# A change to a kernel

A Trainium2 kernel in Tile. Each change is traced through the code before it is run; then its result is given, and at the end why.

## The inputs

From the reference program:

~~~python
D_MODEL = 2048
BATCH = 1
SEQ = 256
DEPTH = 2
CHUNK = 64
EPS = 1e-6
D_POOL = D_MODEL // 2
POOL_WINDOWS = (2, 4, 8, 16)
N_POOL_GROUPS = len(POOL_WINDOWS)
POOL_GROUP = D_POOL // N_POOL_GROUPS
D_CONV = D_MODEL // 2
CONV_K = 31
D_AB_IN = D_POOL + 2 * D_CONV
D_SHORT = D_MODEL
SHORT_K = 3
D_FF = 4 * D_MODEL
N_EVEN = (DEPTH + 1) // 2
N_ODD = DEPTH // 2
DEPTH_2 = 1
N_ATT_HEADS = 8
HEAD_DIM = 128
ATT_WIDTH = N_ATT_HEADS * HEAD_DIM
MOBA_BLOCK = 256
MOBA_TOPK = 3
Q_CHUNK = 128
N_SGU_GROUPS = 8
SGU_GROUP_DIM = 128
SGU_WIDTH = N_SGU_GROUPS * SGU_GROUP_DIM
SGU_CHUNK = 128
IN_SPLITS = (ATT_WIDTH, ATT_WIDTH, ATT_WIDTH, ATT_WIDTH,
             SGU_WIDTH, SGU_WIDTH, SGU_WIDTH,
             D_MODEL, D_MODEL)
IN_WIDTH = 4 * ATT_WIDTH + 3 * SGU_WIDTH + 2 * D_MODEL
NEG_INF = -1e30
_drawn_inputs = setup_inputs
def setup_inputs(seed=0):
    out = dict(first_inputs(seed))
    for name, value in second_inputs(seed + 1).items():
        if name != "x":
            out[name + "_2"] = value
    return out
def setup_inputs(seed=0):
    import zlib
    import numpy as np
    out = dict(_drawn_inputs(seed))
    spreads = {}
    factors = {'ffn_pre_g': 2.84,
     'ffn_post_g': 3.299,
     'conv_ln_g': 4.443,
     'conv_ln_b': 5.141,
     'norm_g_2': 8.0,
     'q_norm_g_2': 30.011,
     'k_norm_g_2': 30.722,
     'sgu_norm_g_2': 27.69,
     'b_spatial_2': 5.959}
    for name, (base, spread) in spreads.items():
        noise = np.random.default_rng([zlib.crc32(name.encode()), seed]).standard_normal(out[name].shape)
        drawn = base * np.exp(spread * noise) if base else spread * noise
        out[name] = __import__('jax').numpy.asarray(drawn.astype(out[name].dtype))
    for name, factor in factors.items():
        out[name] = (out[name] * factor).astype(out[name].dtype)
    return out
~~~

## The kernel

This version passes the check below. Parts that the changes do not touch are left out, as marked.

~~~python
from collections import deque
import numpy as np
import concourse.bacc as bacc
import concourse.bass as bass
import concourse.tile as tile
from concourse import mybir
from concourse.bass_utils import run_bass_kernel_spmd
F32 = mybir.dt.float32
F32R = mybir.dt.float32r
AF = mybir.ActivationFunctionType
ALU = mybir.AluOpType
AX = mybir.AxisListType
P = 128
S = 256
D = 2048
KT = D // P
HALF = 1024
EPS = 1e-6
TAPS = 31
NB = 6
NRAW = 4
NTMP = 10
WINDOWS = (2, 4, 8, 16)
NEG = -1e30
def stream():
# ... lines 26 to 34 stand in the diff
        def f1(c):
            fm(f"w1_{l}", [c * 8 + i for i in range(8)], grouped=(c == 0))
        def f2(c):
            out.extend(("w2", f"w2_{l}", c, d) for d in range(16))
        f1(0)
        for c in range(1, 8):
# ... lines 41 to 47 stand in the diff
    ffn(0)
    fm("sc_in", [b * 16 + j for j in range(16) for b in (1, 2, 0)], grouped=True)
    fm("sc_out", list(range(16)), grouped=True)
    ffn(1)
    for blk in (0, 2, 1, 3, 4, 5, 10, 11):
        out.extend(("as", "in2", blk, i) for i in range(8))
    fm("in2", [32 + j for j in range(8)])
    fm("in2", [24 + j for j in range(8)])
    fm("in2", [48 + j for j in range(8)])
# ... lines 57 to 64 left out
for _n, _c in (("mix_pre", 32), ("mix_post", 32), ("ffn_pre", 32), ("ffn_post", 32),
               ("pool_scale", 8), ("conv_w", 8 * TAPS), ("conv_b", 8), ("ln_g", 8),
               ("ln_b", 8), ("sc_w", 48), ("norm2", 16)):
    _vec(_n, _c)
NV = sum(v[1] for v in VEC.values())
class Body:
    def __init__(self, tc, aps):
        self.tc, self.nc, self.a = tc, tc.nc, aps
        self.seq = stream()
# ... lines 74 to 85 stand in the diff
            self.loaded += 1
    def prep(self, upto):
# ... lines 88 to 108 stand in the diff
            f()
    def take(self, key, n=1):
        for i in range(n):
            assert self.seq[self.cur + i][0] == key[0] and self.seq[self.cur + i][1] == key[1], (
                key, self.seq[self.cur + i])
# ... lines 114 to 116 left out
        self.prep(self.cur + NB)
# ... lines 118 to 121 left out
        got = [self.halves.pop(self.cur + i) for i in range(n)]
        self.cur += n
        return got
    def mm(self, ps, wt, i, xs, k, first, last, wide=True):
        h, l = wt[0][:, i * P:(i + 1) * P], wt[1][:, i * P:(i + 1) * P]
        te = self.nc.tensor
        if wide:
            te.matmul(ps[:, 0:512], h, xs[:, k, 0:512], start=first, stop=False)
            te.matmul(ps[:, 256:512], l, xs[:, k, 0:256], start=False, stop=last)
        else:
            te.matmul(ps[:, 0:256], h, xs[:, k, 0:256], start=first, stop=False)
            te.matmul(ps[:, 0:256], h, xs[:, k, 256:512], start=False, stop=False)
            te.matmul(ps[:, 0:256], l, xs[:, k, 0:256], start=False, stop=last)
    def bank(self, name="ps"):
        return self.psp.tile([P, 512], F32, name=name, tag="ps")
    def unit(self, key, xs, evac, wide=True, nh=2, k0=0):
        got = self.take(key, nh)
        ps = self.bank()
        n = nh * 8
        for k in range(n):
            self.mm(ps, got[k // 8], k % 8, xs, k0 + k, k == 0, k == n - 1, wide)
        self.pending.append(lambda: evac(ps))
# ... lines 144 to 162 stand in the diff
        ps = [self.bank() for _ in range(2)]
        te = self.nc.tensor
        for i in range(8):
            h, l = self.take(key)[0]
            for e in range(2):
                k = 2 * i + e
                if fill:
                    fill(k)
                wh, wl = h[:, e * 512:(e + 1) * 512], l[:, e * 512:(e + 1) * 512]
                for b in range(2):
                    xh = xs[:, k, b * P:(b + 1) * P]
                    xl = xs[:, k, 256 + b * P:256 + (b + 1) * P]
# ... lines 175 to 180 stand in the diff
    def small(self, n, name="sm"):
        return self.sp.tile([P, n], F32, name=name, tag=f"sm{n}", bufs={1: 2, 2: 14, 8: 16, 16: 6}[n])
    def v(self, name, i, n=1):
        o = VEC[name][0]
        return self.vec[:, o + i:o + i + n]
    def add_halves(self, out, ps):
        t = self.tmp("half")
        self.nc.scalar.activation(t, ps[:, 0:256], AF.Copy)
        self.nc.vector.tensor_tensor(out, ps[:, 256:512], t, ALU.add)
    def split(self, hi, lo, src):
        self.nc.scalar.activation(hi, src, AF.Copy)
        self.late.append(lambda: self.nc.vector.tensor_tensor(lo, src, hi.bitcast(F32), ALU.subtract))
    def stat(self, acc, src, k):
        if k == 0:
            self.nc.scalar.activation(acc, src, AF.Square)
        else:
            q = self.tmp("sq")
            self.nc.scalar.activation(q, src, AF.Square)
            self.nc.vector.tensor_tensor(acc, acc, q, ALU.add)
    def token_sums(self, tiles):
        ps = self.bank("ssq")
        n = len(tiles)
        for i, t in enumerate(tiles):
            for b in range(2):
                self.nc.tensor.matmul(ps[:, b:b + 1], t[:, b * P:(b + 1) * P], self.cst["ones"][:, 0:1],
                                      start=i == 0 and b == 0, stop=i == n - 1 and b == 1)
        return ps[:, 0:2]
    def rsqrt(self, ssq, n, w, name="rs", pool_tile=None):
        ve = self.nc.vector
        a, y, t = self.small(w), self.small(w), self.small(w)
        out = pool_tile if pool_tile is not None else self.small(w, name)
        ve.tensor_scalar(a, ssq, 1.0 / n, EPS, ALU.mult, ALU.add)
        self.nc.scalar.activation(t, a, AF.Sqrt)
        ve.reciprocal(y, t)
        u = self.small(w)
        ve.tensor_tensor(u, y, y, ALU.mult)
        w2 = self.small(w)
        ve.scalar_tensor_tensor(w2, u, -0.5, a, ALU.mult, ALU.mult)
        ve.scalar_tensor_tensor(out, w2, 1.5, y, ALU.add, ALU.mult)
        return out
    def bcast(self, col):
        dg = self.tmp("diag")
        for b in range(2):
            self.nc.vector.tensor_scalar(dg[:, b * P:(b + 1) * P], self.cst["ident"], col[:, b:b + 1], None, ALU.mult)
        ps = self.bank("bc")
        self.nc.tensor.matmul(ps[:, 0:256], self.cst["ones"], dg, start=True, stop=True)
        return ps[:, 0:256]
    def warm(self, func):
        d = self.small(1, "warm")
        self.nc.scalar.activation(d, self.cst["ones"][:, 0:1], func)
    def fill_plain(self, g):
        def fill(k):
            hi, lo = self.xs[:, k, 0:256], self.xs[:, k, 256:512]
            self.nc.scalar.activation(hi, self.x[:, k], AF.Copy, scale=g[:, k:k + 1])
# ... lines 235 to 249 stand in the diff
            for k in range(KT):
                self.stat(acc, self.x[:, k], k)
        def h1():
            ssq = self.token_sums([acc])
            self.rsqrt(ssq, D, 2, pool_tile=self.rcol)
        def h2():
            ps = self.bcast(self.rcol)
            self.nc.scalar.activation(self.rbc, ps, AF.Copy)
            self.hold = False
        nop = [lambda: None] * gap
        self.hooks.extend([h0] + nop + [h1] + nop + [h2])
    def post_rms(self, tiles, fold=None):
        ssq = self.token_sums(tiles)
        ve = self.nc.vector
        if fold is None:
            return self.rsqrt(ssq, D, 2)
        f2 = self.small(2)
        ve.tensor_tensor(f2, fold, fold, ALU.mult)
        s2 = self.small(2)
        ve.tensor_tensor(s2, ssq, f2, ALU.mult)
        y = self.rsqrt(s2, D, 2)
# ... lines 271 to 284 stand in the diff
        self.late.append(lambda: self.nc.vector.tensor_tensor(self.acc, self.acc, q, ALU.add))
        if d == KT - 3:
            self.warm(AF.Sqrt)
    def end_phase(self, fold=None):
        self.flush()
        self.run_late()
        return self.bcast(self.post_rms([self.acc, self.sq_last], fold))
    def mixer0(self):
# ... lines 293 to 327 stand in the diff
                return f
            def ev_g(j):
                def f(ps):
                    t = st["v", j]
                    s, sg = self.tmp("gs"), self.tmp("sig")
                    ve.tensor_tensor(s, ps[:, 0:256], self.rbc, ALU.mult)
                    sc.activation(sg, s, AF.Sigmoid)
                    self.late.append(lambda: ve.tensor_tensor(t[:, TAPS - 1:], t[:, TAPS - 1:], sg, ALU.mult))
                    self.bg.append(lambda: tap0(j, t))
                    self.bg.extend([lambda k=k: tap(j, t, k) for k in range(1, TAPS)])
                    self.bg.append(lambda: total(j))
                    if j == 7:
                        self.bg.extend(norm)
                return f
# ... lines 342 to 349 left out
            def total(j):
                if j == 0:
                    st["ln"] = self.lnp.tile([P, 512], F32, name="ln")
                te.matmul(st["ln"][:, 0:256], self.cst["ones"], cv[:, j], start=j == 0, stop=j == 7)
            def center(j):
                ve.scalar_tensor_tensor(cv[:, j], st["ln"][:, 0:256], -1.0 / 1024, cv[:, j], ALU.mult, ALU.add)
# ... lines 356 to 369 left out
            def ln_bc():
                st["rb"] = self.accp.tile([P, S], F32, name="lnr", tag="lnr")
                sc.activation(st["rb"], self.bcast(st["rs"]), AF.Copy)
                self.warm(AF.Silu)
                return 2
            def act(j):
                t, y = self.tmp("ln"), self.tmp("ys")
                ve.tensor_tensor(t, cv[:, j], st["rb"], ALU.mult)
                sc.activation(y, t, AF.Silu, bias=self.v("ln_b", j), scale=self.v("ln_g", j))
                self.split(xs[:, 8 + j, 0:256], xs[:, 8 + j, 256:512], y)
                return 2
            norm = [lambda: center(0)]
# ... lines 382 to 395 stand in the diff
                ve.tensor_scalar(t, ps[:, 0:256], self.v("pool_scale", i), None, ALU.mult)
                self.split(xs[:, i, 0:256], xs[:, i, 256:512], t)
            for g in range(4):
                for e in range(2):
                    ps = self.bank()
                    for k in range(2):
                        i = g * 4 + e * 2 + k
                        self.mm(ps, got[i // 8], i % 8, xp, 2 * g + k, k == 0, k == 1, wide=False)
                    self.pending.append(lambda i=2 * g + e, ps=ps: ev_pool(i, ps))
                self.flush()
            self.run_late()
            def ev_a(d):
                return lambda ps: sc.activation(m[:, d], ps[:, 0:256], AF.Copy)
# ... lines 409 to 417 stand in the diff
                self.bg.popleft()()
                if len(self.late) > 1:
                    self.run_late()
            self.run_late()
            self.rate = 1
            for d in range(16):
                self.unit(("fm", "ab_out"), xs, ev_b(d), wide=False, nh=1, k0=8)
            return self.end_phase()
    def ffn(self, l, rps):
        nc, m = self.nc, self.m
        ve, sc = nc.vector, nc.scalar
        with self.tc.tile_pool(name=f"ffn{l}", bufs=2) as p:
            hid = {}
            def ev1(c, i):
# ... lines 432 to 442 stand in the diff
                    self.unit(("fm", f"w1_{l}"), self.xs, ev1(c, i))
            def ev2(c, d):
                def f(ps):
                    if c == 0:
                        sc.activation(m[:, d], ps[:, 0:256], AF.Copy)
                    else:
# ... lines 449 to 463 stand in the diff
            f2(7)
            return self.end_phase()
# ... lines 466 to 518 stand in the diff
        nc, tc, m, xs, cst = self.nc, self.tc, self.m, self.xs, self.cst
        ve, sc, te = nc.vector, nc.scalar, nc.tensor
        att, su = m[:, 0:8], m[:, 8:16]
        ss8 = lambda: self.small(8)
        scale = 128.0 ** -0.5
        st = {}
        pb = tc.tile_pool(name="b2", bufs=1)
        p0 = pb.__enter__()
        vb = p0.tile([P, 2, 1024], F32, name="vb")
        with tc.tile_pool(name="att", bufs=2) as p:
            qk = {w: p.tile([P, 8, S], F32, name=w, bufs=1) for w in "qk"}
            v = p.tile([P, 2, 1024], F32, name="v", bufs=1)
            def ev_qk(w, c):
                def f(ps):
# ... lines 533 to 546 stand in the diff
                                ve.scalar_tensor_tensor(sl, sl, rs[:, 4 * b + h:4 * b + h + 1], cst["g" + w],
                                                        ALU.mult, ALU.mult)
                        return 1
                    def turn(b):
                        pt = self.bank("tr")
                        for h in range(4):
                            te.transpose(pt[:, h * P:(h + 1) * P], t[b][:, h * P:(h + 1) * P], cst["ident"])
# ... lines 554 to 560 stand in the diff
                    for b in range(2):
                        sc.activation(dst[:, b, c * 512:(c + 1) * 512], ps[b], AF.Copy,
                                      scale=self.rcol[:, b:b + 1])
                return f
            def scores(h):
                ps = self.bank("sc")
                te.matmul(ps[:, 0:128], qk["q"][:, h, 0:128], qk["k"][:, h, 0:128], start=True, stop=True)
                te.matmul(ps[:, 128:384], qk["q"][:, h, 128:256], qk["k"][:, h], start=True, stop=True)
# ... lines 569 to 572 left out
                    ve.scalar_tensor_tensor(t[:, lo:hi], ps[:, lo:hi], scale, cst["mask"][:, ms:256],
                                            ALU.mult, ALU.add)
# ... lines 575 to 583 left out
            def turn_p(h):
                ps = self.bank("pt")
                for i in range(3):
                    te.transpose(ps[:, i * P:(i + 1) * P], st["p", h][:, i * P:(i + 1) * P], cst["ident"])
                t = st["pt", h] = p.tile([P, 384], F32, name="pt", tag="pt")
                sc.activation(t, ps[:, 0:384], AF.Copy)
                return 1
            def heads_out(h):
                ps = self.bank("o")
                t = st["pt", h]
                te.matmul(ps[:, 0:256], v[:, 0, h * P:(h + 1) * P], t[:, 0:256], start=True, stop=False)
                te.matmul(ps[:, 128:256], v[:, 1, h * P:(h + 1) * P], t[:, 256:384], start=False, stop=True)
                sc.activation(att[:, h], ps[:, 0:256], AF.Copy)
# ... lines 597 to 605 stand in the diff
            self.as_group(key, ev_tok(v, 0))
            self.drain()
            for h in range(10):
                if h < 8:
                    self.bg.append(lambda h=h: scores(h))
                if 0 <= h - 1 < 8:
                    self.bg.append(lambda h=h: turn_p(h - 1))
                if 0 <= h - 2 < 8:
                    self.bg.append(lambda h=h: heads_out(h - 2))
# ... lines 615 to 622 left out
        with tc.tile_pool(name="sgu", bufs=1) as p:
# ... lines 624 to 629 left out
            ss = p.tile([P, 16], F32, name="ss")
# ... lines 631 to 644 left out
                ve.scalar_tensor_tensor(sl, sl, st["rs"][:, 8 * b + g:8 * b + g + 1], cst["gs"], ALU.mult, ALU.mult)
# ... lines 646 to 662 left out
                def f(ps):
                    s = self.tmp("ub")
                    self.add_halves(s, ps)
                    ve.tensor_tensor(s, s, self.rbc, ALU.mult)
                    sc.activation(su[:, j], s, AF.Gelu_apprx_tanh)
                return f
            def ev_z(src, dst, j):
                def f(ps):
                    s, z = self.tmp("z"), self.tmp("sz")
                    self.add_halves(s, ps)
                    ve.tensor_tensor(s, s, self.rbc, ALU.mult)
                    sc.activation(z, s, AF.Silu)
                    def g():
                        ve.tensor_tensor(z, z, src[:, j], ALU.mult)
                        sc.activation(dst[:, j, 0:256], z, AF.Copy)
                        ve.tensor_tensor(dst[:, j, 256:512], z, dst[:, j, 0:256].bitcast(F32), ALU.subtract)
                    self.late.append(g)
                return f
            self.rate = 2
            key = ("fm", "in2")
# ... lines 683 to 693 left out
        with tc.tile_pool(name="gate", bufs=2) as p:
            def ev_gate(w):
                def f(ps):
                    s = self.tmp("g")
                    self.add_halves(s, ps)
                    ve.tensor_tensor(s, s, self.rbc, ALU.mult)
                    z = st["gate", w] = p.tile([P, S], F32, name="gate" + w, tag="gate" + w)
                    sc.activation(z, s, AF.Sigmoid)
                return f
            def ev_proj(w, d):
                def f(ps):
                    s = self.tmp("y")
                    self.add_halves(s, ps)
                    if w == "a":
                        ve.tensor_tensor(m[:, d], s, st["gate", w], ALU.mult)
                    else:
                        ve.tensor_tensor(s, s, st["gate", w], ALU.mult)
                        ve.tensor_tensor(m[:, d], m[:, d], s, ALU.add)
                return f
            for d in range(16):
                self.unit(key, xs, ev_gate("a"))
                self.unit(key, xs, ev_gate("b"))
                self.unit(("fm1", "pa"), xa, ev_proj("a", d), nh=1)
                self.unit(("fm1", "pb"), xb, ev_proj("b", d), nh=1)
            def ev_out(d):
                def f(ps):
                    t = p.tile([P, S], F32, name="res", tag="res", bufs=4)
                    ve.tensor_tensor(t, self.x[:, d], ps[:, 0:256], ALU.add)
                    ve.tensor_tensor(t, t, ps[:, 256:512], ALU.add)
                    nc.sync.dma_start(self.a["out"][:, d], t)
                return f
# ... lines 725 to 732 stand in the diff
        pb.__exit__(None, None, None)
    def drain(self):
        while self.bg:
            self.bg.popleft()()
        self.run_late()
    def fill_split(self, src):
        def fill(k):
            hi, lo = self.xs[:, k, 0:256], self.xs[:, k, 256:512]
            self.nc.scalar.activation(hi, src[:, k], AF.Copy)
            self.nc.vector.tensor_tensor(lo, src[:, k], hi.bitcast(F32), ALU.subtract)
        return fill
    def build(self):
        nc, tc, a = self.nc, self.tc, self.a
        with tc.tile_pool(name="base", bufs=1) as base, \
                tc.tile_pool(name="raw", bufs=NRAW) as self.rawp, \
                tc.tile_pool(name="wts", bufs=NB) as self.hp, \
                tc.tile_pool(name="tmp", bufs=NTMP) as self.tp, \
# ... lines 750 to 757 stand in the diff
            self.vec = base.tile([P, NV], F32, name="vec")
            self.rbc = base.tile([P, S], F32, name="rbc")
            self.rcol = base.tile([P, 2], F32, name="rcol")
            cst = base.tile([P, NC], F32, name="cst")
            self.cst = {}
            o = 0
            for name, w in CST:
                self.cst[name] = cst[:, o:o + w]
                o += w
            nc.scalar.dma_start(self.vec, a["vec"])
            nc.scalar.dma_start(cst[:, 0:NSHAPE], a["cst"])
            for i, w in enumerate("qks"):
                nc.scalar.dma_start(self.cst["g" + w], a["rows"][i].partition_broadcast(P))
            rps = self.mixer0()
            rps = self.ffn(0, rps)
# ... lines 773 to 790 stand in the diff
    def fm(w):
        kt, n = w.shape[0] // P, w.shape[1] // P
        return w.reshape(kt // 8, 8, P, n, P).transpose(3, 0, 2, 1, 4)
    in2 = i["w_in_2"][0]
    pw = i["pool_w"][0].reshape(2, 2, 2, P, 2, P)
    src = {"ab_in": fm(i["ab_w_in"][0]), "ab_out": fm(i["ab_w_out"][0]),
           "pool": pw.transpose(0, 3, 1, 4, 2, 5)[None],
# ... lines 798 to 811 stand in the diff
    x = i["x"][0].reshape(S, KT, P).transpose(2, 1, 0)
    cols = {"mix_pre": columns(i["mix_pre_g"]), "mix_post": columns(i["mix_post_g"]),
            "ffn_pre": columns(i["ffn_pre_g"]), "ffn_post": columns(i["ffn_post_g"]),
            "pool_scale": columns(i["pool_scale"]),
            "conv_w": i["conv_w"][0].reshape(TAPS, 8, P).transpose(2, 1, 0).reshape(P, -1),
            "conv_b": columns(i["conv_b"]), "ln_g": columns(i["conv_ln_g"]), "ln_b": columns(i["conv_ln_b"]),
            "sc_w": i["sc_conv_w"][0].reshape(3, KT, P).transpose(2, 1, 0).reshape(P, -1),
# ... lines 819 to 825 stand in the diff
    ins = arrays({n: np.asarray(v) for n, v in inputs.items()})
    nc = bacc.Bacc("TRN2", target_bir_lowering=False, num_devices=1)
    aps = {n: nc.dram_tensor(f"{n}_dram", list(v.shape), mybir.dt.from_np(v.dtype), kind="ExternalInput").ap()
           for n, v in ins.items()}
    aps["out"] = nc.dram_tensor("out_dram", [P, KT, S], F32, kind="ExternalOutput").ap()
# ... lines 831 to 833 left out
    got = r.results[0]["out_dram"]
    return np.ascontiguousarray(got.transpose(2, 1, 0)).reshape(1, S, D)
~~~

## The check

Each version is built for the chip and then run in the instruction-level simulator with its race detector on. The run must end, and the outputs must be finite and agree with the reference within bounds. A version can fail by a data race, a semaphore race, a deadlock, NaN or inf, wrong values, a read of memory that it has not written, or a refusal by the build. The simulator fills memory that was never written with NaN and refuses most reads of bytes that still belong to an earlier tile. Tile gives a tile its slot at its first write; tiles of one tag take their slots in the order in which the code first writes them, while other ready work may be reordered; a deadlock over slots is found when the kernel is built.

## Change 1, to the kernel above

~~~diff
--- before.py
+++ after.py
@@ -26,9 +26,8 @@
     out = []
     def fm(arr, units, grouped=False):
         if grouped:
-            for h in range(2):
-                out.extend(("fm", arr, u, h) for u in units[:3])
-            units = units[3:]
+            out.extend(("g4", arr, tuple(units[:4]), i) for i in range(8))
+            units = units[4:]
         for u in units:
             out.extend(("fm", arr, u, h) for h in range(2))
     def ffn(l):
@@ -41,7 +40,9 @@
             f1(c)
             f2(c - 1)
         f2(7)
-    fm("ab_in", [b * 8 + j for j in range(8) for b in range(3)], grouped=True)
+    fm("ab_in", [8 + b * 8 + j for j in range(7) for b in range(2)], grouped=True)
+    out.extend(("raw", "ab_u", blk, i) for blk in range(2) for i in range(8))
+    fm("ab_in", [15, 23])
     out.extend(("pool", "pool", 0, h) for h in range(2))
     for h in range(2):
         out.extend(("fm", "ab_out", d, h) for d in range(16))
@@ -74,12 +75,13 @@
         self.n = len(self.seq)
         self.cur = self.prepped = self.loaded = 0
         self.raws, self.halves = {}, {}
-        self.pending, self.late = [], []
+        self.pending, self.late, self.waiting = [], [], []
         self.hooks, self.bg = deque(), deque()
         self.hold = False
         self.rate = 1
     def dma(self, upto):
-        while self.loaded < min(upto, self.n):
+        live = [j for j in self.halves if j >= self.cur and self.seq[j][0] == "raw"]
+        while self.loaded < min(upto, self.n, min(live + [self.n]) + NRAW):
             t = self.rawp.tile([P, HALF], F32, name="raw", tag="raw")
             self.nc.sync.dma_start(t, self.a["w"][self.loaded])
             self.raws[self.loaded] = t
@@ -88,21 +90,31 @@
         while self.prepped < min(upto, self.n):
             j = self.prepped
             self.dma(j + 1)
+            if j not in self.raws:
+                break
             raw = self.raws.pop(j)
+            self.prepped += 1
+            if self.seq[j][0] == "raw":
+                self.halves[j] = raw
+                self.dma(self.prepped + NRAW)
+                continue
             h = self.hp.tile([P, HALF], F32R, name="wh", tag="wh")
             l = self.hp.tile([P, HALF], F32R, name="wl", tag="wl")
             self.nc.scalar.activation(h, raw, AF.Copy)
             self.nc.vector.tensor_tensor(l, raw, h.bitcast(F32), ALU.subtract)
             self.halves[j] = (h, l)
-            self.prepped += 1
             if self.cur:
                 self.dma(self.prepped + NRAW)
     def flush(self):
-        if self.hold:
-            return
         todo, self.pending = self.pending, []
         for f in todo:
-            f()
+            rest = f()
+            if callable(rest):
+                self.waiting.append(rest)
+        if not self.hold:
+            todo, self.waiting = self.waiting, []
+            for f in todo:
+                f()
     def run_late(self):
         todo, self.late = self.late, []
         for f in todo:
@@ -144,19 +156,23 @@
     def group(self, key, fill, evacs, wide=True, first=False):
         xs = self.xs
         if first:
-            for i, n in enumerate((1, 3, 4, 6)):
-                self.nc.sync.dma_start(self.x[:, 4 * i:4 * i + 4], self.a["x"][:, 4 * i:4 * i + 4])
-                for k in range(4 * i, 4 * i + 4):
+            for k in range(0, KT, 2):
+                self.nc.sync.dma_start(self.x[:, k:k + 2], self.a["x"][:, k:k + 2])
+                fill(k)
+                fill(k + 1)
+                if k < 12:
+                    self.prep(k // 2 + 1)
+        ps = [self.bank() for _ in range(4)]
+        for i in range(8):
+            h, l = self.take(("g4", key[1]))[0]
+            for e in range(2):
+                k = 2 * i + e
+                if not first:
                     fill(k)
-                self.prep(n)
-            fill = lambda k: None
-        got = self.take((key[0], key[1]), 6)
-        ps = [self.bank() for _ in range(3)]
-        for k in range(KT):
-            fill(k)
-            for u in range(3):
-                self.mm(ps[u], got[(k // 8) * 3 + u], k % 8, xs, k, k == 0, k == KT - 1, wide)
-        for u in range(3):
+                for u in range(4):
+                    o = (e * 4 + u) * P
+                    self.mm(ps[u], (h[:, o:o + P], l[:, o:o + P]), 0, xs, k, k == 0, k == KT - 1, wide)
+        for u in range(4):
             self.pending.append(lambda u=u: evacs[u](ps[u]))
     def as_group(self, key, evac, fill=None):
         xs = self.xs
@@ -175,6 +191,16 @@
                     te.matmul(ps[b], xh, wh, start=k == 0, stop=False)
                     te.matmul(ps[b], xh, wl, start=False, stop=False)
                     te.matmul(ps[b], xl, wh, start=False, stop=k == KT - 1)
+        self.pending.append(lambda: evac(ps))
+    def raw_group(self, key, xf, evac):
+        ps = [self.bank() for _ in range(2)]
+        for i in range(8):
+            w = self.take(key)[0]
+            for e in range(2):
+                k = 2 * i + e
+                for b in range(2):
+                    self.nc.tensor.matmul(ps[b], xf[:, k, b * P:(b + 1) * P], w[:, e * 512:(e + 1) * 512],
+                                          start=k == 0, stop=k == KT - 1)
         self.pending.append(lambda: evac(ps))
     def tmp(self, name="tmp", w=S):
         return self.tp.tile([P, w], F32, name=name, tag="tmp")
@@ -235,15 +261,15 @@
             self.nc.vector.scalar_tensor_tensor(lo, self.x[:, k], g[:, k:k + 1], hi.bitcast(F32),
                                                 ALU.mult, ALU.subtract)
         return fill
-    def fill_post(self, gpost, rps, g):
+    def fill_post(self, rps, g):
         m, plain = self.m, self.fill_plain(g)
         def fill(k):
             t = self.tmp("upd")
-            self.nc.vector.scalar_tensor_tensor(t, m[:, k], gpost[:, k:k + 1], rps, ALU.mult, ALU.mult)
+            self.nc.vector.tensor_tensor(t, m[:, k], rps, ALU.mult)
             self.nc.vector.tensor_tensor(self.x[:, k], self.x[:, k], t, ALU.add)
             plain(k)
         return fill
-    def prenorm_hooks(self, gap=0):
+    def prenorm_hooks(self, gap=1):
         acc = self.accp.tile([P, S], F32, name="acc", tag="acc")
         self.hold = True
         def h0():
@@ -271,14 +297,16 @@
         out = self.small(2)
         ve.tensor_tensor(out, y, fold, ALU.mult)
         return out
-    def m_stat(self, d):
-        m = self.m
+    def m_stat(self, d, g):
+        m, gain = self.m, lambda: self.nc.scalar.activation(m[:, d], m[:, d], AF.Copy, scale=g[:, d:d + 1])
         if d == 0:
             self.acc = self.accp.tile([P, S], F32, name="acc", tag="acc")
             self.nc.scalar.activation(self.acc, m[:, d], AF.Square)
+            gain()
             return
         q = self.tmp("sq")
         self.nc.scalar.activation(q, m[:, d], AF.Square)
+        gain()
         if d == KT - 1:
             self.sq_last = q
             return
@@ -293,35 +321,27 @@
         nc, tc, xs, m = self.nc, self.tc, self.xs, self.m
         ve, sc, te = nc.vector, nc.scalar, nc.tensor
         with tc.tile_pool(name="l0", bufs=1) as p, tc.tile_pool(name="l0r", bufs=3) as pr:
-            u = p.tile([P, 8, 16 + S], F32, name="u")
-            ve.memset(u[:, :, 0:16], 0.0)
+            ut = p.tile([P, 2, 1024], F32, name="ut")
+            win = p.tile([P, 4, 384], F32, name="win")
+            nc.scalar.dma_start(win, self.a["win"])
             cv = p.tile([P, 8, S], F32, name="cv")
             xp = p.tile([P, 8, 512], F32R, name="xp")
             st = {}
-            def ev_u(j):
-                def f(ps):
-                    ve.tensor_tensor(u[:, j, 16:], ps[:, 0:256], self.rbc, ALU.mult)
-                    if j % 2:
-                        pool(j // 2)
-                return f
-            def pool(g):
-                w = WINDOWS[g]
-                pair = u[:, 2 * g:2 * g + 2]
-                src, step = pair, 1
-                while step < w:
-                    nxt = pr.tile([P, 2, 16 + S], F32, name="win", tag="win")
-                    lo = 2 * step - 1
-                    ve.tensor_tensor(nxt[:, :, lo:], src[:, :, lo:], src[:, :, lo - step:16 + S - step], ALU.add)
-                    src, step = nxt, step * 2
-                ve.tensor_tensor(src[:, :, 16:15 + w], src[:, :, 16:15 + w],
-                                 self.cst["pcorr"][:, None, 16 * g:16 * g + w - 1].to_broadcast([P, 2, w - 1]),
-                                 ALU.mult)
-                pd = pr.tile([P, 2, S], F32, name="pd", tag="pd", bufs=2)
-                ve.scalar_tensor_tensor(pd, src[:, :, 16:], 1.0 / w, pair[:, :, 16:], ALU.mult, ALU.subtract)
-                self.split(xp[:, 2 * g:2 * g + 2, 0:256], xp[:, 2 * g:2 * g + 2, 256:512], pd)
+            def ev_u(c):
+                def f(ps):
+                    for b in range(2):
+                        sc.activation(ut[:, b, c * 512:(c + 1) * 512], ps[b], AF.Copy, scale=self.rcol[:, b:b + 1])
+                return f
+            def pool(j):
+                ps = self.bank("pool")
+                g = j // 2
+                te.matmul(ps[:, 0:256], ut[:, 0, j * P:(j + 1) * P], win[:, g, 0:256], start=True, stop=False)
+                te.matmul(ps[:, 128:256], ut[:, 1, j * P:(j + 1) * P], win[:, g, 256:384], start=False, stop=True)
+                sc.activation(xp[:, j, 0:256], ps[:, 0:256], AF.Copy)
+                ve.tensor_tensor(xp[:, j, 256:512], ps[:, 0:256], xp[:, j, 0:256].bitcast(F32), ALU.subtract)
             def ev_v(j):
                 def f(ps):
-                    t = pr.tile([P, TAPS - 1 + S], F32, name="vt", tag="vt", bufs=5)
+                    t = pr.tile([P, TAPS - 1 + S], F32, name="vt", tag="vt", bufs=8)
                     st["v", j] = t
                     ve.memset(t[:, 0:TAPS - 1], 0.0)
                     ve.tensor_tensor(t[:, TAPS - 1:], ps[:, 0:256], self.rbc, ALU.mult)
@@ -382,14 +402,32 @@
             for i in range(1, 8):
                 norm += [lambda i=i: center(i), lambda i=i: var(i - 1)]
             norm += [lambda: var(7), ln_rs, ln_bc] + [lambda j=j: act(j) for j in range(8)]
-            self.rate = 4
+            g = self.v("mix_pre", 0, 16)
+            acc = self.accp.tile([P, S], F32, name="acc", tag="acc")
+            plain = self.fill_plain(g)
+            def fill(k):
+                plain(k)
+                self.stat(acc, self.x[:, k], k)
             key = ("fm", "ab_in")
-            self.group(key, self.fill_plain(self.v("mix_pre", 0, 16)), [ev_u(0), ev_v(0), ev_g(0)], wide=False, first=True)
-            self.prenorm_hooks()
-            for j in range(1, 8):
-                self.unit(key, xs, ev_u(j), wide=False)
+            self.hold = True
+            self.group(key, fill, [ev_v(0), ev_g(0), ev_v(1), ev_g(1)], wide=False, first=True)
+            self.rsqrt(self.token_sums([acc]), D, 2, pool_tile=self.rcol)
+            sc.activation(self.rbc, self.bcast(self.rcol), AF.Copy)
+            self.hold = False
+            self.rate = 3
+            for j in range(2, 7):
                 self.unit(key, xs, ev_v(j), wide=False)
                 self.unit(key, xs, ev_g(j), wide=False)
+            for k in range(KT):
+                sc.activation(m[:, k], self.x[:, k], AF.Copy, scale=g[:, k:k + 1])
+            self.rate = 10
+            for c in range(2):
+                self.raw_group(("raw", "ab_u"), m, ev_u(c))
+            self.rate = 3
+            self.unit(key, xs, ev_v(7), wide=False)
+            self.unit(key, xs, ev_g(7), wide=False)
+            for j in range(8):
+                pool(j)
             got = self.take(("pool", "pool"), 2)
             def ev_pool(i, ps):
                 t = self.tmp("mix")
@@ -409,9 +447,9 @@
             def ev_b(d):
                 def f(ps):
                     ve.tensor_tensor(m[:, d], m[:, d], ps[:, 0:256], ALU.add)
-                    self.m_stat(d)
-                return f
-            self.rate = 8
+                    self.m_stat(d, self.v("mix_post", 0, 16))
+                return f
+            self.rate = 4
             for d in range(16):
                 self.unit(("fm", "ab_out"), xs, ev_a(d), wide=False, nh=1)
             while self.bg:
@@ -432,11 +470,14 @@
                 def f(ps):
                     if i == 0:
                         hid[c] = p.tile([P, 8, 512], F32R, name="hid", tag="hid")
-                    s, a, q = self.tmp("s"), self.tmp("relu"), self.tmp("a2")
+                    s = p.tile([P, S], F32, name="s", tag="s", bufs=10)
                     self.add_halves(s, ps)
-                    ve.scalar_tensor_tensor(a, s, 0.0, self.rbc, ALU.max, ALU.mult)
-                    sc.activation(q, a, AF.Square)
-                    self.split(hid[c][:, i, 0:256], hid[c][:, i, 256:512], q)
+                    def rest():
+                        a, q = self.tmp("relu"), self.tmp("a2")
+                        ve.scalar_tensor_tensor(a, s, 0.0, self.rbc, ALU.max, ALU.mult)
+                        sc.activation(q, a, AF.Square)
+                        self.split(hid[c][:, i, 0:256], hid[c][:, i, 256:512], q)
+                    return rest
                 return f
             def f1(c, first=0):
                 for i in range(first, 8):
@@ -449,15 +490,15 @@
                         ve.tensor_tensor(m[:, d], m[:, d], ps[:, 0:256], ALU.add)
                     ve.tensor_tensor(m[:, d], m[:, d], ps[:, 256:512], ALU.add)
                     if c == 7:
-                        self.m_stat(d)
+                        self.m_stat(d, self.v("ffn_post", 16 * l, 16))
                 return f
             def f2(c):
                 for d in range(16):
                     self.unit(("w2", f"w2_{l}"), hid[c], ev2(c, d), nh=1)
-            fill = self.fill_post(self.v("mix_post", 16 * l, 16), rps, self.v("ffn_pre", 16 * l, 16))
-            self.group(("fm", f"w1_{l}"), fill, [ev1(0, i) for i in range(3)])
+            fill = self.fill_post(rps, self.v("ffn_pre", 16 * l, 16))
+            self.group(("fm", f"w1_{l}"), fill, [ev1(0, i) for i in range(4)])
             self.prenorm_hooks()
-            f1(0, 3)
+            f1(0, 4)
             for c in range(1, 8):
                 f1(c)
                 f2(c - 1)
@@ -466,53 +507,55 @@
     def mixer1(self, rps):
         nc, m, xs = self.nc, self.m, self.xs
         ve, sc = nc.vector, nc.scalar
-        with self.tc.tile_pool(name="sc", bufs=3) as p:
+        with self.tc.tile_pool(name="sc", bufs=4) as p:
             st = {}
             r2 = p.tile([P, S], F32, name="r2", bufs=1)
             def ev_c(j):
                 def f(ps):
-                    if j == 0:
-                        ve.tensor_tensor(r2, self.rbc, self.rbc, ALU.mult)
-                    st["c"] = p.tile([P, S], F32, name="c", tag="c")
-                    self.add_halves(st["c"], ps)
+                    st["c", j] = p.tile([P, S], F32, name="c", tag="c")
+                    self.add_halves(st["c", j], ps)
                 return f
             def ev_u(j):
                 def f(ps):
-                    s = self.tmp("u")
+                    s = p.tile([P, S], F32, name="u", tag="u")
                     self.add_halves(s, ps)
-                    t = st["t"] = p.tile([P, 2 + S], F32, name="cu", tag="cu")
-                    ve.memset(t[:, 0:2], 0.0)
-                    ve.tensor_tensor(s, s, r2, ALU.mult)
-                    ve.tensor_tensor(t[:, 2:], s, st["c"], ALU.mult)
-                    o = st["o"] = p.tile([P, S], F32, name="co", tag="co")
-                    ve.tensor_scalar(o, t[:, 0:S], self.v("sc_w", 3 * j), None, ALU.mult)
-                    for k in (1, 2):
-                        ve.scalar_tensor_tensor(o, t[:, k:k + S], self.v("sc_w", 3 * j + k), o, ALU.mult, ALU.add)
+                    ve.tensor_tensor(s, s, st["c", j], ALU.mult)
+                    def rest():
+                        if j == 0:
+                            ve.tensor_tensor(r2, self.rbc, self.rbc, ALU.mult)
+                        t = p.tile([P, 2 + S], F32, name="cu", tag="cu")
+                        ve.memset(t[:, 0:2], 0.0)
+                        ve.tensor_tensor(t[:, 2:], s, r2, ALU.mult)
+                        o = st["o", j] = p.tile([P, S], F32, name="co", tag="co")
+                        ve.tensor_scalar(o, t[:, 0:S], self.v("sc_w", 3 * j), None, ALU.mult)
+                        for k in (1, 2):
+                            ve.scalar_tensor_tensor(o, t[:, k:k + S], self.v("sc_w", 3 * j + k), o,
+                                                    ALU.mult, ALU.add)
+                    return rest
                 return f
             def ev_b(j):
                 def f(ps):
-                    s = self.tmp("b")
+                    s = p.tile([P, S], F32, name="b", tag="b")
                     self.add_halves(s, ps)
-                    ve.tensor_tensor(m[:, j], s, st["o"], ALU.mult)
+                    return lambda: ve.tensor_tensor(m[:, j], s, st["o", j], ALU.mult)
                 return f
             key = ("fm", "sc_in")
-            fill = self.fill_post(self.v("ffn_post", 0, 16), rps, self.v("mix_pre", 16, 16))
-            self.group(key, fill, [ev_c(0), ev_u(0), ev_b(0)])
+            evs = [e(j) for j in range(16) for e in (ev_c, ev_u, ev_b)]
+            fill = self.fill_post(rps, self.v("mix_pre", 16, 16))
+            self.group(key, fill, evs[:4])
             self.prenorm_hooks()
-            for j in range(1, 16):
-                self.unit(key, xs, ev_c(j))
-                self.unit(key, xs, ev_u(j))
-                self.unit(key, xs, ev_b(j))
+            for e in evs[4:]:
+                self.unit(key, xs, e)
             def ev_o(d):
                 def f(ps):
                     self.add_halves(m[:, d], ps)
-                    self.m_stat(d)
+                    self.m_stat(d, self.v("mix_post", 16, 16))
                 return f
             self.flush()
             self.run_late()
             key = ("fm", "sc_out")
-            self.group(key, self.fill_split(m), [ev_o(d) for d in range(3)])
-            for d in range(3, 16):
+            self.group(key, self.fill_split(m), [ev_o(d) for d in range(4)])
+            for d in range(4, 16):
                 self.unit(key, xs, ev_o(d))
             return self.end_phase(fold=self.rcol)
     def hybrid(self, rps):
@@ -533,14 +576,19 @@
                     t = [p.tile([P, 512], F32, name="tok", tag="tok", bufs=4) for _ in range(2)]
                     ss = self.small(8)
                     for b in range(2):
-                        sc.activation(t[b], ps[b], AF.Copy, scale=self.rcol[:, b:b + 1])
+                        sc.activation(t[b], ps[b], AF.Copy)
                     for b in range(2):
                         q = p.tile([P, 512], F32, name="tsq", tag="tsq", bufs=1)
                         sc.activation(q, t[b], AF.Square)
                         ve.tensor_reduce(ss[:, 4 * b:4 * b + 4], q.rearrange("p (h d) -> p h d", h=4),
                                          AX.X, ALU.add)
                     def norm():
+                        r8 = self.rcol[:, :, None].to_broadcast([P, 2, 4])
+                        halves = lambda a: a.rearrange("p (b h) -> p b h", b=2)
+                        for _ in range(2):
+                            ve.tensor_tensor(halves(ss), halves(ss), r8, ALU.mult)
                         rs = self.rsqrt(ss, 128, 8)
+                        ve.tensor_tensor(halves(rs), halves(rs), r8, ALU.mult)
                         for b in range(2):
                             for h in range(4):
                                 sl = t[b][:, h * P:(h + 1) * P]
@@ -554,7 +602,7 @@
                         sc.activation(qk[w][:, 4 * c:4 * c + 4, b * P:(b + 1) * P],
                                       pt.rearrange("p (h t) -> p h t", h=4), AF.Copy)
                         return 1
-                    self.bg.extend([norm, lambda: 1, lambda: 1, lambda: turn(0), lambda: turn(1)])
+                    return lambda: self.bg.extend([norm, lambda: 1, lambda: 1, lambda: turn(0), lambda: turn(1)])
                 return f
             def ev_tok(dst, c):
                 def f(ps):
@@ -597,9 +645,9 @@
                 return 1
             self.rate = 1
             key = ("as", "in2")
-            fill = self.fill_post(self.v("ffn_post", 16, 16), rps, self.v("norm2", 0, 16))
+            fill = self.fill_post(rps, self.v("norm2", 0, 16))
             self.as_group(key, ev_qk("q", 0), fill)
-            self.prenorm_hooks(gap=1)
+            self.prenorm_hooks(gap=2)
             self.as_group(key, ev_qk("k", 0))
             self.as_group(key, ev_qk("q", 1))
             self.as_group(key, ev_qk("k", 1))
@@ -725,8 +773,8 @@
             self.flush()
             self.run_late()
             key = ("fm", "out2")
-            self.group(key, self.fill_split(m), [ev_out(d) for d in range(3)])
-            for d in range(3, 16):
+            self.group(key, self.fill_split(m), [ev_out(d) for d in range(4)])
+            for d in range(4, 16):
                 self.unit(key, xs, ev_out(d))
             self.flush()
         pxa.__exit__(None, None, None)
@@ -750,8 +798,7 @@
                 tc.tile_pool(name="small", bufs=4) as self.sp, \
                 tc.tile_pool(name="acc", bufs=2) as self.accp, \
                 tc.tile_pool(name="ps", bufs=7, space=bass.MemoryType.PSUM) as self.psp, \
-                tc.tile_pool(name="ln", bufs=1, space=bass.MemoryType.PSUM) as self.lnp, \
-                tc.manual_schedule():
+                tc.tile_pool(name="ln", bufs=1, space=bass.MemoryType.PSUM) as self.lnp:
             self.x = base.tile([P, KT, S], F32, name="x")
             self.m = base.tile([P, KT, S], F32, name="m")
             self.xs = base.tile([P, KT, 512], F32R, name="xs")
@@ -773,18 +820,22 @@
             rps = self.mixer1(rps)
             rps = self.ffn(1, rps)
             self.hybrid(rps)
-CST = (("ident", P), ("ones", P), ("mask", 2 * P), ("pcorr", 64), ("gq", P), ("gk", P), ("gs", P))
+CST = (("ident", P), ("ones", P), ("mask", 2 * P), ("gq", P), ("gk", P), ("gs", P))
 NC = sum(w for _, w in CST)
 NSHAPE = NC - 3 * P
 def shape_constants():
     t = np.arange(P)
     mask = np.zeros((P, 2 * P), np.float32)
     mask[:, P:] = np.where(t[None, :] <= t[:, None], 0.0, NEG)
-    corr = np.ones((4, 16), np.float32)
+    return np.concatenate([np.eye(P, dtype=np.float32), np.ones((P, P), np.float32), mask], axis=1)
+def window_means():
+    s, t = np.arange(S)[:, None], np.arange(S)[None, :]
+    out = np.empty((P, len(WINDOWS), 384), np.float32)
     for g, w in enumerate(WINDOWS):
-        corr[g, :w - 1] = w / np.arange(1, w, dtype=np.float32)
-    return np.concatenate([np.eye(P, dtype=np.float32), np.ones((P, P), np.float32), mask,
-                           np.broadcast_to(corr.reshape(1, 64), (P, 64))], axis=1).astype(np.float32)
+        a = np.where((s <= t) & (t - s < w), 1.0 / np.minimum(t + 1, w), 0.0) - (s == t)
+        out[:, g, 0:256] = a[0:P]
+        out[:, g, 256:384] = a[P:, P:]
+    return out
 def columns(a):
     return np.asarray(a).reshape(-1, P).T
 def weight_stream(i):
@@ -798,14 +849,19 @@
            "sc_in": fm(i["sc_w_in"][0]), "sc_out": fm(i["sc_w_out"][0]),
            "in2": fm(in2), "pa": fm(i["w_proj_a_2"][0]), "pb": fm(i["w_proj_b_2"][0]),
            "out2": fm(i["w_out_2"][0])}
-    as2 = in2.reshape(8, 2, P, 22, 512).transpose(3, 0, 2, 1, 4)
+    by_row = {n: w.reshape(8, 2, P, -1, 512).transpose(3, 0, 2, 1, 4)
+              for n, w in (("in2", in2), ("ab_u", i["ab_w_in"][0]))}
     for l in range(2):
         src[f"w1_{l}"] = fm(i["ffn_w1"][l])
         src[f"w2_{l}"] = i["ffn_w2"][l].reshape(8, 8, P, 16, P).transpose(0, 3, 2, 1, 4)
     seq = stream()
     out = np.empty((len(seq), P, HALF), np.float32)
     for j, (kind, name, a, b) in enumerate(seq):
-        part = (as2 if kind == "as" else src[name])[a, b]
+        if kind == "g4":
+            for q, u in enumerate(a):
+                out[j].reshape(P, 2, 4, P)[:, :, q] = src[name][u, b // 4, :, 2 * (b % 4):2 * (b % 4) + 2]
+            continue
+        part = (by_row[name] if kind in ("as", "raw") else src[name])[a, b]
         out[j].reshape(part.shape)[...] = part
     return out
 def arrays(i):
@@ -819,7 +875,7 @@
             "norm2": columns(i["norm_g_2"])}
     c = np.ascontiguousarray
     return {"x": c(x), "w": weight_stream(i), "vec": c(np.concatenate([cols[n] for n in VEC], axis=1)),
-            "cst": shape_constants(),
+            "cst": shape_constants(), "win": window_means(),
             "rows": c(np.stack([i["q_norm_g_2"], i["k_norm_g_2"], i["sgu_norm_g_2"]])),
             "wsp": c(i["w_spatial_2"][0].transpose(2, 0, 1)), "bsp": c(i["b_spatial_2"].reshape(1, -1))}
 def kernel(**inputs):
~~~

### Trace

1. Hunks in order.
   - `stream`: grouped entries become eight `g4` blocks for four units. `ab_in` starts at column block 8, and 16 `raw` entries are added.
   - `dma`/`prep`: tag `raw`, 4 slots, with raw blocks kept live.
   - `flush`: gains a `waiting` list.
   - `group`: 4 banks. `raw_group`: 2 banks, F32 operands.
   - `fill_post`/`m_stat`: the gain moves into `m`.
   - `mixer0`: `ut`, `win`, and `vt` with 8 slots; the pooling becomes matmuls.
   - `ffn`: tag `s`, 10 slots. `mixer1`: tags c, u, b, cu, co, 4 slots each.
   - `hybrid`: norm scaling through `r8`, gap 2.
   - `build`: `manual_schedule` removed.
   - Constants and host packing: `pcorr` out, `window_means` in.

2. Packing of `g4`. `fm` gives [unit, half, P, 8, P]. Block b takes half b//4 and rows 2*(b%4) and +1, shape [P,2,P], into `[:, :, q]` of [P,2,4,P]. The kernel reads `o = (e * 4 + u) * P` with `k = 2*i + e`. For i=0, k=0,1 come from half 0 rows 0,1. For i=5, k=10,11 come from half 1 rows 2,3. For i=7, k=14,15 come from rows 6,7. The layouts agree. The first four `ab_in` units are 8,16,9,17, that is v0,g0,v1,g1, matching the evacs. `sc_in` gives c0,u0,b0,c1, which is `evs[:4]`.

3. Raw blocks. `by_row["ab_u"]` is [6,8,P,2,512], and blocks 0,1 are columns 0..1023, the old u units. Each part is 1024 wide. `w[:, e*512:...]` meets `xf[:, 2i+e]`. Output is 128 tokens by 512 columns, one bank. `m` and `raw` are both F32 in SBUF, legal for TensorE.

4. Can a raw slot be reloaded before its matmuls? Let R be the first raw entry. Prepped early, it makes live=[R], so `loaded` stops at R+4: R..R+3 fill four slots. At `take` of R, `prep(R+6)` reaches R+3, and at R+4 the `j not in self.raws` test breaks. R is popped and its four matmuls are emitted. The next take has minimum R+1 and loads R+4 into R's slot, after those readers. At R+15, entries up to R+18 load, and the split ones free their raws through `h` and `l`. At R+16 no live raw remains and prep resumes. Requested entries are always prepped, because the limit is at least cur+4.

5. `wh`/`wl`, 6 slots. Group takes one block per trip, and prep reaches cur+5, whose slot belonged to cur-1, already multiplied. In the first group `prep(k//2+1)` gives 1..6. This matches six slots.

6. `mixer0` start. Do v0,g0,v1,g1 read `rbc` before it is written? `flush` now runs evacs even under hold. The four are appended only after the group's last take. Next come `rsqrt(... pool_tile=self.rcol)` and `sc.activation(self.rbc, ...)`, with no take between. The first `unit` comes later, so `rbc` has its writer. Banks: 4 pending, plus ssq, plus bc, is 6 of 7.

7. Pooling. `ut[:, b, c*512...]` is token-major, scaled by `rcol[:, b:b+1]`. `m` receives x times gain for all 16 k before `raw_group`. Evac c=0 runs by a take of group 1, evac c=1 by the v7 or g7 take, before `pool(j)`. Window matrix: for w=2, t=0 the weight is 1-1=0; for t=1 it is 0.5 at s=0 and 0.5-1 at s=1. That equals mean minus input. Block s≥128 reaches only t≥128, so `win[:, g, 256:384]` suffices. The first matmul has start over 0:256 and the second adds on 128:256, where bits are set. The Trainium skill's PSUM page states add-where-set, so both halves are right. The VectorE subtraction has one PSUM input.

8. Convolution. `vt` has 8 slots for 8 values of j, so no reuse wait exists. The take body around `bg` is left out; the printed order of late, tap0, taps is unchanged. There are 32 items per j, 224 for j=0..6.

9. Gain move. The square is emitted, then `gain()` in place on `m[:, d]`. Tile orders that write after the read. The sum uses ungained values, and `fill_post` gives m·g·rps, the old product. Indices: mix_post 0 and 16, ffn_post 16*l. All match the former calls. In `mixer1` the fold is untouched by the gain.

10. `ffn` hold. The hooks are h0, nop, h1, nop, h2. The take's hook line is left out; taking one hook per take, waiting grows 4,5,6,7,8, and nine if flush precedes the hook. `s` has 10 slots. Do the rests exhaust tag `tmp`? Each leaves one a2 for the `late` subtraction. The ninth rest has eight a2 held plus its relu and a2: 10 of 10. The `half` tiles of earlier evacs are already consumed. It fits; moreover the late subtraction allocates nothing in `tmp`, so with `manual_schedule` gone it may also be issued earlier.

11. `mixer1`. By release at most c0..c2, u0..u2, b0..b2 exist, three of four slots. The waiting order is u0,b0,u1,b1,..., so `st["o", j]` is set before the b lambda reads it. r2 is written in u0's rest, first. The product (u·c)·r² equals the old one.

12. `hybrid`. ss times r twice, then rs times r: (t·r) normalised. `ss` index 4b+h matches `(b h)`, and `r8` is [P,2,4]. Seven hooks fit in k0's eight takes. The tok tag has 4 slots: q0 and k0 fill them, then q0's five bg items have run by the end of q1's eight takes, before q1's evac needs two slots. k0's turns are likewise issued during q1. `sm8` uses seven tiles a norm plus waiting ss, below 16.

13. Removal of manual scheduling. Could a reordered first write deadlock? In code order every slot request waits only on earlier instructions, by steps 4, 5, 10, 11 and 12, and same-tag order is kept, so that order remains feasible. `token_sums` writes column 1 without start after column 0 with start. Both depend on the same tile and bank, and Tile keeps queue order for TensorE within a bank.

14. Space. `mixer0`'s pools: new ut 8192, win 6144, cv 8192, xp 16384, vt about 9216, together 48128. Old: u 8704, cv, xp, win 6528, pd 4096, vt 5720, about 49624. It shrinks. `ffn`: 32768+10240=43008, below that same peak. `mixer1` is about 21.6 KB. PSUM stays 7+1 banks; a group needs four plus the `rps` bank.

15. Constants. NSHAPE = 896-384 = 512, and the array is 128+128+256. `win` is [P,4,384] on both sides, loaded by DMA before use.

16. Weighing: no printed line yields a fault. The riskiest new access is the kept raw slot, closed by `min(live + [self.n]) + NRAW`; the next is the exact 10-tile `tmp` demand. The forecast is that the version passes, with residual doubt from the unseen take body.

Verdict before the run: it passes the check (chance of passing: 82 in 100).

### Result

The version passed the check.

## Why change 1 passed

A near version deadlocked:

~~~text
DeadlockException: Deadlock detected!
Tile s_3672 (needed by I-3677, InstTensorTensor from kernel.py::215) is waiting for a slot of tag 'tmp' of pool 'tmp' (bufs=10); all of that tag's slots are held by half_3675, s_3333, s_3339, s_3345, s_3351, s_3396, s_3447, s_3512, s_3563, s_3615.
Tile wh_4079 (needed by I-4081, InstActivation from kernel.py::103) is waiting for a slot of tag 'wh' (without tag= or offset=, a tile's tag is its name) of pool 'wts' (bufs=6); all of that tag's slots are held by wh_3937, wh_3943, wh_3992, wh_3998, wh_4047, wh_4053.
[cut]
~~~

From that version to this one:

~~~diff
--- before.py
+++ after.py
@@ -270,5 +270,5 @@
             plain(k)
         return fill
-    def prenorm_hooks(self, gap=2):
+    def prenorm_hooks(self, gap=1):
         acc = self.accp.tile([P, S], F32, name="acc", tag="acc")
         self.hold = True
@@ -471,7 +471,8 @@
                     if i == 0:
                         hid[c] = p.tile([P, 8, 512], F32R, name="hid", tag="hid")
-                    s, a, q = self.tmp("s"), self.tmp("relu"), self.tmp("a2")
+                    s = p.tile([P, S], F32, name="s", tag="s", bufs=10)
                     self.add_halves(s, ps)
                     def rest():
+                        a, q = self.tmp("relu"), self.tmp("a2")
                         ve.scalar_tensor_tensor(a, s, 0.0, self.rbc, ALU.max, ALU.mult)
                         sc.activation(q, a, AF.Square)
@@ -507,5 +508,5 @@
         nc, m, xs = self.nc, self.m, self.xs
         ve, sc = nc.vector, nc.scalar
-        with self.tc.tile_pool(name="sc", bufs=3) as p:
+        with self.tc.tile_pool(name="sc", bufs=4) as p:
             st = {}
             r2 = p.tile([P, S], F32, name="r2", bufs=1)
@@ -647,5 +648,5 @@
             fill = self.fill_post(rps, self.v("norm2", 0, 16))
             self.as_group(key, ev_qk("q", 0), fill)
-            self.prenorm_hooks()
+            self.prenorm_hooks(gap=2)
             self.as_group(key, ev_qk("k", 0))
             self.as_group(key, ev_qk("q", 1))
~~~

The tightest place is the `ffn` evacuation under `self.hold`: each `ev1` runs at once, but its `rest` waits, so every `s` stays live until the release. The line that keeps this right is `s = p.tile([P, S], F32, name="s", tag="s", bufs=10)`. `a, q = self.tmp("relu"), self.tmp("a2")` stays within `tmp`.

The near version took `s` from `tmp`, with `gap=2`. Its message lists nine `s` tiles and `half_3675` holding all ten slots. `s_3672`, the tenth `s`, needs a slot for the `tensor_tensor` of `add_halves`, and that same instruction is the reader that would free `half_3675`. The nine `s` tiles are read only in their rests. Those rests first write `relu` tiles of the same tag, later in code order, so they cannot go ahead of `s_3672`. That closes the cycle; the `wh` line is likely a consequence.

The rule is that same-tag first writes keep code order, as the check states; the message gives the holders. `gap=1` cuts the hooks from seven to five, leaving at most nine waiting evacuations by the count of hooks per take, whose line is left out. No run shows whether either edit alone suffices.

On a chip. No chip run of this version is shown, and a pass in the simulator leaves that open.

The trace in hindsight. Step 10 decided it. It counted the waiting rests as "4,5,6,7,8, and nine" against ten `s` slots, and `tmp` as eight `a2` plus one `relu` and one `a2`, 10 of 10. Both hold as upper bounds. It is the place where the near version broke, though step 16 ranked the raw slot first and this second. Steps 8, 10 and 12 rest on the left-out lines of `take` for the rate of hooks and background items. The pass settles, for the build and the simulator, the doubt about removing `manual_schedule` (step 13), the raw-slot reload (step 4) and the `tmp` demand (step 10).

To carry over. When a change defers the readers of a temporary behind a hold, count the tiles of its tag live at the release, with the helper's own temporary added. Check that no deferred reader must first write a tile of that same full tag.
